# A change to a kernel

A Trainium2 kernel in Tile for eight cores. Each change is traced through the code before it is run; then its result is given, and at the end why.

## The inputs

From the reference program:

~~~python
D_MODEL = 1024
BATCH = 1
SEQ = 1024
DEPTH = 1
NSA_HEADS = 8
NSA_KV_GROUPS = 2
NSA_GROUP = NSA_HEADS // NSA_KV_GROUPS
NSA_HEAD_DIM = 64
ROPE_DIM = NSA_HEAD_DIM // 4
ROPE_THETA = 500000.0
CMP_BLOCK = 32
CMP_STRIDE = 16
CMP_HIDDEN = 256
SLC_BLOCK = 64
SLC_TOPK = 16
WINDOW = 512
Q_BLOCK = 128
RET_HEADS = 4
RET_QK_DIM = 128
RET_V_DIM = 256
RET_CHUNK = 128
RET_ROPE_THETA = 10000.0
D_FF = 2816
CONV_WIDTH = 3
EPS = 1e-6
NEG = -1e30
NSA_Q_W = NSA_HEADS * NSA_HEAD_DIM
NSA_KV_W = NSA_KV_GROUPS * NSA_HEAD_DIM
RET_QK_W = RET_HEADS * RET_QK_DIM
RET_V_W = RET_HEADS * RET_V_DIM
IN_SPLITS = (NSA_Q_W, 6 * NSA_KV_W, 3 * NSA_HEADS, RET_QK_W, RET_QK_W, RET_V_W, RET_V_W, 2 * D_MODEL)
IN_PROJ_W = sum(IN_SPLITS)
kernel_name = 'hybrid_nsa_retention_convffn'
_drawn_inputs = setup_float32
def setup_float32(seed: int = 0) -> dict:
    key = jax.random.key(0)
    ks = jax.random.split(key, 20)
    f32 = jnp.float32
    L = DEPTH
    def nrm(k, shape, fan_in):
        return jax.random.normal(k, shape, f32) * (fan_in ** -0.5)
    def gain(k, shape):
        return 1.0 + 0.02 * jax.random.normal(k, shape, f32)
    return {
        'x': jax.random.normal(ks[0], (BATCH, SEQ, D_MODEL), f32),
        'norm_mix_w': gain(ks[1], (L, D_MODEL)),
        'w_in': nrm(ks[2], (L, D_MODEL, IN_PROJ_W), D_MODEL),
        'cmp_pe_k': 0.02 * jax.random.normal(ks[3], (L, CMP_BLOCK, NSA_HEAD_DIM), f32),
        'cmp_w1_k': nrm(ks[4], (L, CMP_BLOCK * NSA_HEAD_DIM, CMP_HIDDEN), CMP_BLOCK * NSA_HEAD_DIM),
        'cmp_w2_k': nrm(ks[5], (L, CMP_HIDDEN, NSA_HEAD_DIM), CMP_HIDDEN),
        'cmp_pe_v': 0.02 * jax.random.normal(ks[6], (L, CMP_BLOCK, NSA_HEAD_DIM), f32),
        'cmp_w1_v': nrm(ks[7], (L, CMP_BLOCK * NSA_HEAD_DIM, CMP_HIDDEN), CMP_BLOCK * NSA_HEAD_DIM),
        'cmp_w2_v': nrm(ks[8], (L, CMP_HIDDEN, NSA_HEAD_DIM), CMP_HIDDEN),
        'w_nsa_branch': nrm(ks[9], (L, NSA_Q_W, D_MODEL), NSA_Q_W),
        'ret_gn_w': gain(ks[10], (L, RET_HEADS, RET_V_DIM)),
        'w_ret_branch': nrm(ks[11], (L, RET_V_W, D_MODEL), RET_V_W),
        'w_mix_out': nrm(ks[12], (L, D_MODEL, D_MODEL), D_MODEL),
        'norm_ffn_w': gain(ks[13], (L, D_MODEL)),
        'w_ffn_up': nrm(ks[14], (L, D_MODEL, 2 * D_FF), D_MODEL),
        'ffn_conv_w': nrm(ks[15], (L, CONV_WIDTH, 2 * D_FF), CONV_WIDTH),
        'ffn_conv_b': 0.01 * jax.random.normal(ks[16], (L, 2 * D_FF), f32),
        'w_ffn_down': nrm(ks[17], (L, D_FF, D_MODEL), D_FF),
        'norm_final_w': gain(ks[18], (D_MODEL,)),
    }
def setup_float32(seed=0):
    import zlib
    import numpy as np
    out = dict(_drawn_inputs(seed))
    spreads = {}
    factors = {'norm_mix_w': 3.577,
     'cmp_pe_k': 64.0,
     'cmp_pe_v': 64.0,
     'ret_gn_w': 8.0,
     'norm_ffn_w': 11.746,
     'ffn_conv_b': 24.031,
     'norm_final_w': 8.435}
    for name, (base, spread) in spreads.items():
        noise = np.random.default_rng([zlib.crc32(name.encode()), seed]).standard_normal(out[name].shape)
        drawn = base * np.exp(spread * noise) if base else spread * noise
        out[name] = jnp.asarray(drawn.astype(out[name].dtype))
    for name, factor in factors.items():
        out[name] = (out[name] * factor).astype(out[name].dtype)
    return out
def setup_inputs():
    return {k: jnp.asarray(v).astype(jnp.bfloat16) for k, v in setup_float32(0).items()}
~~~

## The kernel

This version passes the check below. Parts that the changes do not touch are left out, as marked.

~~~python
import numpy as np
import ml_dtypes
from contextlib import ExitStack
import concourse.bass as bass
import concourse.tile as tile
from concourse import mybir
from concourse.kernels.custom_comms.operand import get_peer_info
from concourse.libnrt import ArmIdentity
BF = mybir.dt.bfloat16
F32 = mybir.dt.float32
ACT = mybir.ActivationFunctionType
ALU = mybir.AluOpType
AX = mybir.AxisListType
NPBF = ml_dtypes.bfloat16
S = 1024
EPS = 1e-6
NEG = -1e30
FF = 352
GROUPS = [list(range(8))]
def input_shard_spec():
    q = ("core_b", "hbm")
    return {
        "cmp_w1_k": (None, None, q),
        "cmp_w1_v": (None, None, q),
        "cmp_w2_k": (None, q, None),
        "cmp_w2_v": (None, q, None),
    }
def _rope(dim, theta):
    half = dim // 2
    inv = np.power(np.float32(theta), -np.arange(half, dtype=np.float32) / half)
    ang = np.arange(S, dtype=np.float32)[:, None] * inv[None, :].astype(np.float32)
    return np.cos(ang).astype(np.float64), np.sin(ang).astype(np.float64)
# ... lines 33 to 57 left out
        ret[h, 0], ret[h, 1] = cr * qd, sr * qd
        ret[h, 2], ret[h, 3] = cr * kd, sr * kd
    pick = np.zeros((3, 3, S))
    for b in range(3):
        pick[b, b] = 1.0
    valid0 = (p >= 31).astype(np.float32)[:, None]
    return dict(
        ident=ident.astype(NPBF), masks=masks.astype(NPBF), cmp_ct=cmp_bias.T.astype(NPBF).copy(),
        rope_n=rope_n.astype(np.float32).copy(), ret=ret.reshape(8, 2 * 64, S).astype(NPBF),
        valid0=valid0, pick=pick.astype(NPBF),
    )
def _peer(arm, rank):
    want = arm.logical - arm.logical % 8 + rank
    node = arm.node_id_4
    dst = next(a for a in (ArmIdentity(node * 128 + k, n=256) for k in range(128)) if a.logical == want)
    return get_peer_info(arm.pa, dst.pa), get_peer_info(dst.pa, arm.pa)
def kernel(tc, ins, outs):
    nc = tc.nc
    T = {k: nc.inline_tensor(v, name="tab_" + k) for k, v in _tables().items()}
    x = ins["x"][0]
    w_in = ins["w_in"][0].rearrange("(k p) c -> p k c", p=128)
    out = outs[0][0]
    pid = nc.sync.snap(nc.sync.partition_id())
    grp = nc.sync.snap(pid // 4)
    rh = nc.sync.snap(pid // 2)
    rside = nc.sync.snap(pid % 2)
    gp2 = nc.gpsimd.snap((nc.gpsimd.partition_id() // 2) * 2)
    apid = nc.scalar.snap(nc.scalar.partition_id())
    vpid = nc.vector.snap(nc.vector.partition_id())
    vg4 = nc.vector.snap((vpid // 4) * 4)
    mm = nc.tensor.matmul
    V, A, PE = nc.vector, nc.scalar, nc.tensor
    D = nc.sync.dma_start
    DA = nc.scalar.dma_start
    K = tc.keep_in_program_order
    def KD(**k):
        return K(D(**k))
    def KA(**k):
        return K(DA(**k))
    es = ExitStack()
    with es:
        W = es.enter_context(tc.sbuf_pool(name="W", bufs=1))
        psA = es.enter_context(tc.psum_pool(name="psA", bufs=4))
        psB = es.enter_context(tc.psum_pool(name="psB", bufs=1))
        psC = es.enter_context(tc.psum_pool(name="psC", bufs=2))
        psD = es.enter_context(tc.psum_pool(name="psD", bufs=1))
        def bank(shape=(128, 512), dt=F32):
            return psA.tile(list(shape), dt, name="bank", tag="bank")
        def fbank(shape=(128, 512), dt=F32):
            return psB.tile(list(shape), dt, name="fbank", tag="fbank")
        def cbank(shape=(128, 512), dt=F32):
            return psC.tile(list(shape), dt, name="cbank", tag="cbank")
        def dbank(shape=(128, 512), dt=F32):
            return psD.tile(list(shape), dt, name="dbank", tag="dbank")
        streams = iter(range(100))
        def exchange(dst, src, pat, how, ns=3000):
            with tc.collective(replica_groups=GROUPS, shared_outs=[dst], sems=1, stream=next(streams)) as cc:
                (recv,) = cc.sems
                inc = cc.remote_dma_broadcast_einops(dst, src, remote_sem=recv, **{how: pat})
                cc.wait_inc(recv, inc, acquire=[dst], expected_ns=ns)
        def allgather(dst, src, ns=3000):
            exchange(dst, src, "R p f -> S p R f", "repeat", ns)
        def gather(pairs):
            with tc.collective(replica_groups=GROUPS, shared_outs=[d for d, _ in pairs], sems=len(pairs), stream=next(streams)) as cc:
                incs = [cc.remote_dma_broadcast_einops(d, s_, remote_sem=sem, repeat="R p f -> S p R f") for (d, s_), sem in zip(pairs, cc.sems)]
                for (d, _), sem, inc in zip(pairs, cc.sems, incs):
                    cc.wait_inc(sem, inc, acquire=[d], expected_ns=1000)
        def wt(shape, name, dt=BF, pool=None, **k):
            return (pool or W).tile(list(shape), dt, name=name, **k)
# ... lines 127 to 129 left out
        cmp_tc = msk[:, 768:1280].rearrange("p (i c) -> p i c", c=64)
        wret = wt([128, 8, 1024], "wret", tag="wret")
        wnsa = wt([128, 4, 1024], "wnsa")
        wmix = wt([128, 8, 1024], "wmix")
        wup = wt([128, 8, 2, FF], "wup")
        orT = wt([128, 8, 128], "orT")
        hTa = wt([128, 8, 4, 128], "hTa", tag="bigA")
        hTb = wt([128, 8, 4, 128], "hTb", tag="bigB")
        xT = wt([128, 8, 128], "xT")
        ones_bf = wt([128, 128], "ones_bf")
        cvec = wt([8, FF], "cvec")
        nvec = wt([8, 128], "nvec")
        cvT = wt([128, 3, 8], "cvT", F32)
# ... lines 143 to 150 left out
        X = half.enter_context(tc.sbuf_pool(name="X", bufs=3))
        E = early.enter_context(tc.sbuf_pool(name="E", bufs=1))
# ... lines 153 to 169 left out
        cmp_ct = wt([128, S], "cmp_ct", pool=S1)
        def wslice(dst, off, n):
            KD(out=dst, in_=w_in[:, :, bass.ds(off, n)])
        ks = wt([128, 4, 256], "ks", pool=S1)
        kw = wt([128, 4, 256], "kw", pool=S1)
# ... lines 175 to 177 left out
        V.memset(kc[:], 0.0)
        KD(out=xt[:], in_=x[bass.ds(pid * 128, 128), :])
        DA(out=ident[:], in_=T["ident"][:, :])
        DA(out=wnm[:], in_=ins["norm_mix_w"][0].rearrange("(k p) -> k p", p=128))
        for k in range(0, 8, 4):
            KD(out=wkv[:, k:k + 4], in_=w_in[:, k:k + 4, 512:1280])
        KD(out=tabk[:], in_=T["rope_n"][:, bass.ds(pid, 1), :])
        wslice(wq3[:, :, 0:64], pid * 64, 64)
        wslice(wq3[:, :, 64:192], pid * 128 + 2328, 128)
        with nc.allow_non_contiguous_dma(reason="three gate columns"):
            wslice(wq3[:, :, 192:195], pid * 3 + 1280, 3)
# ... lines 189 to 192 left out
        V.tensor_scalar(out=ssq[:], in0=ssq[:], scalar1=1.0 / 1024, scalar2=EPS, op0=ALU.mult, op1=ALU.add)
        nc.gpsimd.tensor_tensor(out=ssq[:], in0=ssq[:], in1=cneg[:, 0:1], op=ALU.pow)
        tp = cbank((128, 8), BF)
# ... lines 196 to 207 left out
        def hT(k, c):
            return (hTa, hTb)[k // 4][:, c * 4:(c + 1) * 4, k % 4, :]
        def hTt(k, i):
            return (hTa, hTb)[k // 4][:, i, k % 4, :]
# ... lines 212 to 214 left out
        KD(out=gate[0:1, 0:1], in_=hTa[0:1, 7, 0, 0:1])
        wslice(wqr[:], rside * 512 + rh * 128 + 1304, 128)
        KD(out=tabq[:], in_=T["rope_n"][:, :, :])
        KD(out=msk[:], in_=T["masks"][:, :])
        KD(out=ks[64:67], in_=T["pick"][1].rearrange("p (r t) -> p r t", r=4))
        KD(out=kw[64:67], in_=T["pick"][2].rearrange("p (r t) -> p r t", r=4))
        KD(out=kc[64:67, :], in_=T["pick"][0, :, 0:128])
        KD(out=gate[0:1, 2:3], in_=hTb[0:1, 7, 0, 0:1])
        KD(out=pe2[:, 0:64], in_=ins["cmp_pe_k"][0])
        KD(out=pe2[:, 64:128], in_=ins["cmp_pe_v"][0])
# ... lines 225 to 228 left out
        KD(out=tabr[0:64], in_=T["ret"][bass.ds(pid, 1), :, :].rearrange("o (a p) s -> p (o a) s", p=64))
        V.tensor_copy(out=tabr[64:128], in_=tabr[0:64])
        wslice(wgr[:], pid * 128 + 3352, 128)
        wslice(wgm[:], pid * 256 + 4376, 256)
        KD(out=gnwb[:], in_=ins["ret_gn_w"][0].rearrange("h e -> (h e)")[None, bass.ds(pid * 128, 128)].to_broadcast([128, 128]))
        KD(out=cmp_ct[:], in_=T["cmp_ct"][:, :])
        KD(out=valid0[:], in_=T["valid0"][:, :])
        KD(out=cvec[0:6, :], in_=ins["ffn_conv_w"][0].rearrange("j (g c) -> (j g) c", g=2)[:, bass.ds(pid * FF, FF)])
        KD(out=cvec[6:8, :], in_=ins["ffn_conv_b"][0].rearrange("(g c) -> g c", g=2)[:, bass.ds(pid * FF, FF)])
        KD(out=nvec[:], in_=ins["norm_ffn_w"][0].rearrange("(k p) -> k p", p=128))
        def rope16(buf, tab, shape):
            t1 = X.tile(list(shape) + [16], F32, name="rp1", bufs=2)
            t2 = X.tile(list(shape) + [16], F32, name="rp2", bufs=2)
            V.tensor_tensor(out=t1[:], in0=buf[..., 0:16], in1=tab[0], op=ALU.mult)
            V.tensor_tensor(out=t2[..., 0:8], in0=buf[..., 8:16], in1=tab[1], op=ALU.mult)
            V.tensor_tensor(out=t2[..., 8:16], in0=buf[..., 0:8], in1=tab[2], op=ALU.mult)
            V.tensor_tensor(out=buf[..., 0:16], in0=t1[:], in1=t2[:], op=ALU.add)
# ... lines 246 to 253 left out
        V.tensor_copy(out=kvs[:, :, 0, :], in_=p0[:, :, 2, :])
        V.tensor_copy(out=kvs[:, :, 1, :], in_=p1[:, :, 1, :])
# ... lines 256 to 265 left out
        tp = cbank((128, 2, 2, 128), BF)
# ... lines 267 to 269 left out
        V.tensor_copy(out=snd[:, :, 0:2, :], in_=tp[:])
# ... lines 271 to 279 left out
        for kk in range(2):
            for i in range(8):
                for k in range(kk * 4, kk * 4 + 4):
                    mm(pq[i // 2][:, i % 2, 0:195], lhsT=hTt(k, i), rhs=wq3[:, k, 0:195], start=(k == 0 and i % 2 == 0), stop=(k == 7), skip_group_check=True)
        for i in range(0, 8, 2):
            p = pq[i // 2]
# ... lines 286 to 293 left out
        marks = {}
        qk = wt([128, 2, S], "qk", pool=S1)
        qr, kr = qk[:, 0, :], qk[:, 1, :]
        qkm = wt([128, S], "qkm", pool=S1)
        def ret_rope(t1, t2, c):
            cs = slice(c * 512, (c + 1) * 512)
            p2 = bank()
            with tc.issue_after(marks["s1"].ins):
                mm(p2[:], lhsT=swap_r, rhs=t1[:], start=True, stop=False)
                mm(p2[:], lhsT=ident[:], rhs=t2[:], start=False, stop=True)
            A.copy(out=qkm[:, cs], in_=p2[:])
        def ret_proj():
            pend = []
            for c in range(2):
                p = (dbank, cbank)[c]()
                for k in range(8):
                    mm(p[:], lhsT=wqr[:, k, :], rhs=hT(k, c), start=(k == 0), stop=(k == 7))
                    yield
                raw = X.tile([128, 512], BF, name="raw")
                A.copy(out=raw[:], in_=p[:])
                cs = slice(c * 512, (c + 1) * 512)
                t1 = X.tile([128, 512], BF, name="t1")
                t2 = X.tile([128, 512], BF, name="t2")
                V.tensor_tensor(out=t1[:], in0=raw[:], in1=tabr[:, 1, cs], op=ALU.mult)
                V.tensor_tensor(out=t2[:], in0=raw[:], in1=tabr[:, 0, cs], op=ALU.mult)
                pend.append((t1, t2, c))
            for _ in range(10):
                yield
            ret_rope(*pend[0])
            yield
            ret_rope(*pend[1])
            with tc.collective(replica_groups=GROUPS, shared_outs=[qk[:]], sems=1, stream=next(streams)) as cc:
                (recv,) = cc.sems
                for arm in tc.SwitchCoreId([mybir.EngineType.Pool], n=256):
                    rank = arm.logical % 8
                    for r in (rank ^ 1, rank):
                        to, _ = _peer(arm, r)
                        cc.remote_dma(qk[:, rank % 2, :], qkm[:], remote_sem=recv, pid=to.peer_pid, routing_id=to.peer_routing_id, dma_engine_mask=to.peer_dma_mask)
                    total = sum(bin(_peer(arm, r)[1].peer_dma_mask).count("1") for r in (rank ^ 1, rank))
                    cc.wait_inc(recv, total, acquire=[qk[:]], expected_ns=3000)
            while True:
                yield
        cmpT = wt([128, S], "cmpT", pool=S1)
        vsw = wt([128, 8, 2, 65], "vsw", pool=S1)
        vc = wt([128, 65], "vc", pool=S1)
        V.memset(vc[:], 0.0)
        V.memset(vc[:, 64:65], 2.0)
        V.memset(vsw[:, :, :, 64:65], 2.0)
        def pick(a, rows=slice(0, 128)):
            return kvall[rows, :, a, :]
        V.tensor_copy(out=ks[0:64].rearrange("p a (r t) -> p (a r) t", t=128), in_=pick(0, slice(0, 64)))
        V.tensor_copy(out=kw[0:64].rearrange("p a (r t) -> p (a r) t", t=128), in_=pick(0, slice(64, 128)))
        A.copy(out=cmpT[:].rearrange("p (r t) -> p r t", r=8), in_=pick(1))
        A.copy(out=vsw[:, :, :, 0:64], in_=pick(2).rearrange("p r (b d) -> p r b d", b=2))
        ksf = ks[:].rearrange("p r t -> p (r t)")
        kwf = kw[:].rearrange("p r t -> p (r t)")
        rp = ret_proj()
        def step(g, n=1):
            for _ in range(n):
                next(g)
        def loads():
            for k in range(0, 8, 2):
                KA(out=wret[:, k:k + 2], in_=ins["w_ret_branch"][0].rearrange("(k p) c -> p k c", p=128)[:, k:k + 2, :])
                yield
            for k in range(0, 4, 2):
                KA(out=wnsa[:, k:k + 2], in_=ins["w_nsa_branch"][0].rearrange("(k p) c -> p k c", p=128)[:, k:k + 2, :])
                yield
            for k in range(0, 8, 2):
                KA(out=wmix[:, k:k + 2], in_=ins["w_mix_out"][0].rearrange("(k p) c -> p k c", p=128)[:, k:k + 2, :])
                yield
            up_src = ins["w_ffn_up"][0].rearrange("(k p) (g c) -> p k g c", p=128, g=2)
            for k in range(0, 8, 4):
                for g in range(2):
                    KA(out=wup[:, k:k + 4, g], in_=up_src[:, k:k + 4, g, bass.ds(apid * FF, FF)])
                    yield
            while True:
                yield
        ld = loads()
        grs = wt([128, 8, 128], "grs", pool=S1)
        gms = wt([128, 2, 8, 128], "gms", pool=S1)
        gnwh = wt([128, 128], "gnwh", pool=S1)
        V.tensor_scalar(out=gnwh[:], in0=gnwb[:], scalar1=0.5, scalar2=None, op0=ALU.mult)
        def filler():
            for h in range(2):
                p = fbank((128, 4, 128))
                for z in range(4):
                    for k in range(8):
                        mm(p[:, z, :], lhsT=hTt(k, h * 4 + z), rhs=wgr[:, k, :], start=(k == 0), stop=(k == 7))
                        if k % 4 == 3:
                            yield
                th = X.tile([128, 4, 128], BF, name="th", bufs=2)
                A.activation(out=th[:], in_=p[:], func=ACT.Tanh, scale=0.5)
                gc = X.tile([128, 4, 128], BF, name="gc", bufs=2)
                g1 = X.tile([128, 4, 128], BF, name="g1", bufs=2)
                A.copy(out=gc[:], in_=p[:])
                V.scalar_tensor_tensor(out=g1[:], in0=th[:], scalar=1.0, in1=gc[:], op0=ALU.add, op1=ALU.mult)
                V.tensor_tensor(out=grs[:, h * 4:h * 4 + 4, :], in0=g1[:], in1=gnwh[:].rearrange("p (o f) -> p o f", o=1).to_broadcast([128, 4, 128]), op=ALU.mult)
            for g in range(2):
                for c in range(2):
                    p = (fbank, dbank)[c * g]()
                    for k in range(8):
                        mm(p[:], lhsT=wgm[:, k, g * 128:(g + 1) * 128], rhs=hT(k, c), start=(k == 0), stop=(k == 7))
                        yield
                    A.activation(out=gms[:, g, c * 4:c * 4 + 4, :], in_=p[:].rearrange("p (s t) -> p s t", t=128), func=ACT.Tanh, scale=0.5)
            while True:
                yield
        fl_ = [filler()]
        def fill(n=1):
            for _ in range(n):
                next(fl_[0])
        mx = wt([128, 8, 3, 2], "mx", F32, pool=S1)
        nmx = wt([128, 8, 67], "nmx", pool=S1)
# ... lines 406 to 408 left out
        def s1(i):
            q = qz[:, i * 128:(i + 1) * 128]
            jobs = []
            for b, key in ((1, ksf), (2, kwf)):
                blocks = list(range(0 if b == 1 else max(0, i - 4), i + 1))
                for n, a in enumerate(range(0, len(blocks), 4)):
                    bl = blocks[a:a + 4]
                    if b == 2 and len(blocks) == 5:
                        bl = blocks[0:3] if n == 0 else blocks[3:5]
                    def job(bl=bl, b=b, key=key, n=n):
                        p = bank()
                        wdt = 128 * len(bl)
                        masks = [(bi, m_diag) for bi in range(len(bl)) if bl[bi] == i]
                        if b == 2 and i - 4 in bl:
                            masks.append((bl.index(i - 4), m_far))
                        marks["s1"] = mm(p[:, 0:wdt], lhsT=q, rhs=key[:, bl[0] * 128:bl[0] * 128 + wdt], start=True, stop=not masks)
                        for z, (bi, m_) in enumerate(masks):
                            mm(p[:, bi * 128:(bi + 1) * 128], lhsT=ident[:], rhs=m_, start=False, stop=(z == len(masks) - 1))
                        V.reduce_max(out=mx[:, i, b, n:n + 1], in_=p[:, 0:wdt], axis=AX.X)
                    jobs.append(job)
            return jobs
        def s1c(i):
            with tc.high_priority():
                q = qz[:, i * 128:(i + 1) * 128]
                p = cbank((128, 64))
                mm(p[:], lhsT=q, rhs=kc[:, 0:64], start=True, stop=False)
                mm(p[:], lhsT=ident[:], rhs=cmp_tc[:, i, :], start=False, stop=True)
                V.reduce_max(out=mx[:, i, 0, 0:1], in_=p[:], axis=AX.X)
        def put_max(h0):
            with tc.high_priority():
                V.tensor_reduce(out=mx1[:, h0:h0 + 4, :], in_=mx[:, h0:h0 + 4], axis=AX.X, op=ALU.max)
                V.tensor_scalar(out=nmx[:, h0:h0 + 4, 64:67], in0=mx1[:, h0:h0 + 4, :], scalar1=-1.0, scalar2=None, op0=ALU.mult)
                p = cbank((67, 512))
                for z in range(4):
                    marks["max"] = mm(p[:, z * 128:(z + 1) * 128], lhsT=nmx[:, h0 + z, :], rhs=ident[:], start=True, stop=True)
                V.tensor_copy(out=qa[64:67, h0 * 128:h0 * 128 + 512], in_=p[64:67, :])
        def s2(c):
            jobs = []
            for j in range(8):
                for b, key, P in ((1, ksf, Ps), (2, kwf, Pw)):
# ... lines 449 to 452 left out
                    def job(b=b, key=key, P=P, j=j, lo=lo, hi=hi):
                        p = bank()
                        masks = []
                        if lo == j * 128:
                            masks.append((0, m_diagT))
                        if b == 2 and (j + 4) * 128 >= lo and (j + 5) * 128 <= hi:
                            masks.append(((j + 4) * 128 - lo, m_farT))
                        marks["s2"] = mm(p[:, 0:hi - lo], lhsT=key[:, j * 128:(j + 1) * 128], rhs=qa[:, lo:hi], start=True, stop=not masks)
                        for z, (o, m_) in enumerate(masks):
                            mm(p[:, o:o + 128], lhsT=ident[:], rhs=m_, start=False, stop=(z == len(masks) - 1))
                        A.activation(out=P[j][:, lo - j * 128:hi - j * 128], in_=p[:, 0:hi - lo], func=ACT.Exp, scale=0.125)
                    jobs.append(job)
            def jobc():
                p = bank()
                mm(p[:], lhsT=kc[:], rhs=qa[:, c * 512:(c + 1) * 512], start=True, stop=False)
                mm(p[:], lhsT=ident[:], rhs=cmp_ct[:, c * 512:(c + 1) * 512], start=False, stop=True)
                A.activation(out=Pc[:, c * 512:(c + 1) * 512], in_=p[:], func=ACT.Exp, scale=0.125)
            return [jobc] + jobs
# ... lines 471 to 473 left out
        def pv(i):
            p = (cbank if i < 4 else bank)((128, 3, 65))
            for b, P, lo in ((1, Ps, 0), (2, Pw, max(0, i - 4))):
                for j in range(lo, i + 1):
                    with tc.issue_after(marks["s2"].ins):
                        mm(p[:, b, :], lhsT=P[j][:, (i - j) * 128:(i - j + 1) * 128], rhs=vsw[:, j, b - 1, :], start=(j == lo), stop=(j == i))
            with tc.issue_after(marks["s2"].ins):
                mm(p[:, 0, :], lhsT=Pc[:, i * 128:(i + 1) * 128], rhs=vc[:], start=True, stop=True)
            V.reciprocal(out=rec[:, i, :], in_=p[:, :, 64])
            V.scalar_tensor_tensor(out=coef[:, i, :], in0=gt[:, i, :], scalar=1.0, in1=rec[:, i, :], op0=ALU.add, op1=ALU.mult)
            if i == 0:
                V.tensor_tensor(out=coef[:, 0, 0:1], in0=coef[:, 0, 0:1], in1=valid0[:], op=ALU.mult)
            oa = X.tile([128, 64], F32, name="oa")
            if True:
                V.tensor_scalar(out=oa[:], in0=p[:, 0, 0:64], scalar1=coef[:, i, 0:1], scalar2=None, op0=ALU.mult)
            V.scalar_tensor_tensor(out=oa[:], in0=p[:, 1, 0:64], scalar=coef[:, i, 1:2], in1=oa[:], op0=ALU.mult, op1=ALU.add)
            V.scalar_tensor_tensor(out=oas[:, i, :], in0=p[:, 2, 0:64], scalar=coef[:, i, 2:3], in1=oa[:], op0=ALU.mult, op1=ALU.add)
        oret = wt([128, 8, 128], "oret", F32, pool=S1)
        st6 = wt([128, 8, 6], "st6", F32, pool=S1)
# ... lines 493 to 495 left out
        def retention():
            for n in range(9):
                if n < 8:
                    ns = slice(n * 128, (n + 1) * 128)
                    p = bank((128, 128))
                    mm(p[:], lhsT=kr[:, ns], rhs=qr[:, ns], start=True, stop=True)
                    scs[n] = X.tile([128, 128], BF, name="sc")
                    V.tensor_tensor(out=scs[n][:], in0=p[:], in1=causal01, op=ALU.mult)
                    if n < 7:
                        pk = cbank((128, 128), BF)
                        PE.transpose(pk[:], kr[:, ns], ident[:])
                        krts[n] = X.tile([128, 128], BF, name="krt")
                        A.copy(out=krts[n][:], in_=pk[:])
                yield
                if n:
                    m = n - 1
                    ms = slice(m * 128, (m + 1) * 128)
                    po = bank((128, 128))
                    mm(po[:], lhsT=scs[m][:], rhs=vr[:, m, :], start=True, stop=(m == 0))
                    if m < 7:
                        mm(state[:], lhsT=krts[m][:], rhs=vr[:, m, :], start=(m == 0), stop=(m == 6), skip_group_check=True)
                    if m:
                        mm(po[:], lhsT=qr[:, ms], rhs=sbfs[m][:], start=False, stop=True)
                    if m < 7:
                        sbfs[m + 1] = X.tile([128, 128], BF, name="sbf")
                        A.copy(out=sbfs[m + 1][:], in_=state[:])
                    yield
                    V.bn_stats(out=st6[:, m, :], in_=po[:])
                    A.copy(out=oret[:, m, :], in_=po[:])
                    V.bn_aggr(out=stats[:, m, :], in_=st6[:, m, :])
            while True:
                yield
        hb = wt([128, 64], "hb", F32, pool=S1)
        g1 = wt([128, 64], "cg1", F32, pool=S1)
# ... lines 530 to 533 left out
        def compress():
# ... lines 535 to 538 left out
            for l in range(32):
                mm(ph[:, 0:63], lhsT=w1[:, l, :], rhs=cmpT[:, l:l + 62 * 16 + 1:16], start=(l == 0), stop=(l == 31), skip_group_check=True)
            for l in range(32):
                mm(ph[:, 63:64], lhsT=w1[:, l, :], rhs=peT[:, l:l + 1], start=(l == 0), stop=(l == 31), skip_group_check=True)
            V.tensor_copy(out=g1[:], in_=ph[:])
            V.tensor_scalar(out=hb[:], in0=g1[:], scalar1=g1[:, 63:64], scalar2=None, op0=ALU.add)
            V.tensor_tensor(out=g1[:], in0=hb[:], in1=hb[:], op=ALU.mult)
            V.tensor_scalar(out=g1[:], in0=g1[:], scalar1=0.044715, scalar2=1.0, op0=ALU.mult, op1=ALU.add)
            V.tensor_tensor(out=g1[:], in0=g1[:], in1=hb[:], op=ALU.mult)
            A.activation(out=g2[:], in_=g1[:], func=ACT.Tanh, scale=0.7978845608028654)
            V.tensor_scalar(out=hb[:], in0=hb[:], scalar1=0.5, scalar2=None, op0=ALU.mult)
            V.scalar_tensor_tensor(out=hid[:], in0=g2[:], scalar=1.0, in1=hb[:], op0=ALU.add, op1=ALU.mult)
            step(rp, 4)
            pc = cbank((128, 64))
            mm(pc[:], lhsT=w2[:], rhs=hid[:], start=True, stop=True)
            V.tensor_copy(out=csend[:], in_=pc[:])
            allgather(call[:], csend[:], 0)
# ... lines 556 to 563 left out
            for job in s1(i):
                job()
                step(rp, 1 if job is None else 2)
            if i == 2:
                compress()
        stall = wt([128, 8, 16], "stall", F32, pool=S1)
        pw = []
        sth = wt([128, 2, 8], "sth", F32, pool=S1)
        def group_stats():
            V.tensor_scalar(out=sth[:, 0, :], in0=stats[:, :, 0], scalar1=-0.5, scalar2=None, op0=ALU.mult)
            V.tensor_scalar(out=sth[:, 1, :], in0=stats[:, :, 1], scalar1=0.5, scalar2=0.5 * EPS, op0=ALU.mult, op1=ALU.add)
            allgather(stall[:], sth[:].rearrange("p a b -> p (a b)"), 0)
        mean = wt([128, 8], "mean", F32, pool=S1)
        var = wt([128, 8], "var", F32, pool=S1)
        dif = wt([128, 8], "dif", F32, pool=S1)
        st2 = wt([128, 2, 2, 8], "st2", F32, pool=S1)
        def group_norm():
            G = nc.gpsimd
            G.tensor_copy(out=st2[:].rearrange("p r a b -> p r (a b)"), in_=stall[:, bass.ds(gp2, 2), :])
            G.tensor_tensor(out=dif[:], in0=st2[:, 0, 0, :], in1=st2[:, 1, 0, :], op=ALU.subtract)
            G.tensor_tensor(out=dif[:], in0=dif[:], in1=dif[:], op=ALU.mult)
            G.tensor_tensor(out=var[:], in0=st2[:, 0, 1, :], in1=st2[:, 1, 1, :], op=ALU.add)
            G.tensor_tensor(out=var[:], in0=var[:], in1=dif[:], op=ALU.add)
            G.tensor_tensor(out=var[:], in0=var[:], in1=cneg[:], op=ALU.pow)
            G.tensor_tensor(out=mean[:], in0=st2[:, 0, 0, :], in1=st2[:, 1, 0, :], op=ALU.add)
            pw.append(G.tensor_tensor(out=mean[:], in0=mean[:], in1=var[:], op=ALU.mult))
        rt = retention()
        for z, job in enumerate(s1(4) + s1(5)):
            job()
            step(rp, 1)
            if z % 2:
                fill(1)
        step(rp, 8)
        for z, job in enumerate(s1(6) + s1(7)):
            job()
            step(rt, 2)
            fill(1)
            if z % 2:
                next(ld)
        step(rt, 20)
        group_stats()
        early.close()
        L = half.enter_context(tc.sbuf_pool(name="L", bufs=1, reuse_waits="tile"))
        Ps = [wt([128, S - 128 * j], f"Ps{j}", pool=L) for j in range(8)]
        Pw = [wt([128, min(640, S - 128 * j)], f"Pw{j}", pool=L) for j in range(8)]
        Pc = wt([128, S], "Pc", pool=L)
        cs_ = wt([128, 64], "cs_", pool=S1)
        with tc.high_priority():
            with nc.allow_low_precision(reason="bf16 operand of the next matmul"):
                V.tensor_reduce(out=cs_[:], in_=call[:, bass.ds(vg4, 4), :].rearrange("p r c -> p c r"), axis=AX.X, op=ALU.add)
            V.tensor_copy(out=kc[0:64, 0:63], in_=cs_[0:64, 0:63])
            tp = cbank((64, 128), BF)
            PE.transpose(tp[:], cs_[:], ident[:])
            V.tensor_copy(out=vc[0:63, 0:64], in_=tp[0:63, 64:128])
        fill(8)
        for i in range(8):
            s1c(i)
            if i % 3 == 0:
                next(ld)
        fill(2)
        put_max(0)
        fill(4)
        put_max(4)
        fill(2)
        group_norm()
        ors = wt([128, 8, 128], "ors", pool=L)
        orx = wt([128, 8, 128], "orx")
        for z, job in enumerate(s2(0) + s2(1)):
            job()
            if z % 3 == 2:
                fill(1)
            if z % 2 == 0 and z < 16:
                i = z // 2
                on = X.tile([128, 128], BF, name="on")
                V.tensor_scalar(out=on[:], in0=oret[:, i, :], scalar1=var[:, i:i + 1], scalar2=mean[:, i:i + 1], op0=ALU.mult, op1=ALU.add)
                V.tensor_tensor(out=ors[:, i, :], in0=on[:], in1=grs[:, i, :], op=ALU.mult)
            if z == 15:
                exchange(orx[:], ors[:], "R p S f -> S p R f", "rearrange")
            if z >= 11 and z % 2 and z < 19:
                pv((z - 11) // 2)
            if z in (21, 23, 25):
                pv((z - 13) // 2)
            if z < 12:
                next(ld)
        pv(7)
        for _ in range(12):
            next(ld)
        oax = wt([128, 8, 64], "oax")
        exchange(oax[:], oas[:], "R p S f -> S p R f", "rearrange")
        fill(40)
        gm = wt([128, 8, 2, 128], "gm")
        exchange(gm[:], gms[:], "R p g S f -> S p R g f", "rearrange", 1000)
        gmf = gm[:].rearrange("p r g t -> p (r g) t")
        tp = cbank((128, 4, 8), BF)
        for a in range(3):
            n = min(128, FF - a * 128)
            PE.transpose(tp[0:n, a, :], cvec[:, a * 128:a * 128 + n], ident[0:8, 0:8])
        PE.transpose(tp[:, 3, :], nvec[:], ident[0:8, 0:8])
        A.copy(out=cvT[:, 0:2], in_=tp[:, 0:2])
        A.copy(out=cvT[0:96, 2], in_=tp[0:96, 2])
        A.copy(out=wnf[:], in_=tp[:, 3])
        for k in range(8):
            A.activation(out=wup[:, k], in_=wup[:, k], func=ACT.Copy, scale=wnf[:, k:k + 1])
        pas, pbs = [], []
        for z in range(2):
            tp = cbank((128, 4, 128), BF)
            for k in range(4):
                PE.transpose(tp[:, k, :], orx[:, z * 4 + k, :], ident[:])
            V.tensor_copy(out=orT[:, z * 4:z * 4 + 4, :], in_=tp[:])
        for z in range(2):
            pb = bank((128, 4, 128))
            for c in range(4):
                c0 = (z * 4 + c) * 128
                for k in range(8):
                    mm(pb[:, c, :], lhsT=wret[:, k, c0:c0 + 128], rhs=orT[:, k, :], start=(k == 0), stop=(k == 7))
            pbs.append(pb)
        mbs = []
        mbb = wt([128, 4, 4, 128], "mbb", F32, tag="bigB")
        for z in range(2):
            mb = mbb[:, z]
            V.scalar_tensor_tensor(out=mb, in0=gmf[:, 8 + z * 4:12 + z * 4, :], scalar=1.0, in1=pbs[z][:], op0=ALU.add, op1=ALU.mult)
            mbs.append(mb)
        oaT = wt([128, 4, 128], "oaT")
        tp = cbank((128, 4, 128), BF)
        oaf = oax[:].rearrange("p r f -> p (r f)")
        for k in range(4):
            PE.transpose(tp[:, k, :], oaf[:, k * 128:(k + 1) * 128], ident[:])
        V.tensor_copy(out=oaT[:], in_=tp[:])
        for z in range(2):
            pa = bank((128, 4, 128))
            for c in range(4):
                c0 = (z * 4 + c) * 128
                for k in range(4):
                    mm(pa[:, c, :], lhsT=wnsa[:, k, c0:c0 + 128], rhs=oaT[:, k, :], start=(k == 0), stop=(k == 3))
            pas.append(pa)
        half.close()
        S2 = es.enter_context(tc.sbuf_pool(name="S2", bufs=1, reuse_waits="tile"))
        X = es.enter_context(tc.sbuf_pool(name="X2", bufs=3, reuse_waits="tile"))
        wfin = wt([128, 1024], "wfin", pool=S2)
        wdn = [wt([128, 8, 1024], f"wdn{j}", pool=S2) for j in range(3)]
        dn_src = ins["w_ffn_down"][0].rearrange("(r q) c -> q r c", q=FF)
        def load_down(j):
            n = min(128, FF - j * 128)
            for r in range(0, 8, 2):
                KD(out=wdn[j][0:n, r:r + 2, :], in_=dn_src[j * 128:j * 128 + n, r:r + 2, :])
        mT = wt([128, 8, 128], "mT", pool=S2)
        for z in range(2):
            ma = X.tile([128, 4, 128], F32, name="ma", bufs=2)
            V.scalar_tensor_tensor(out=ma[:], in0=gmf[:, z * 4:z * 4 + 4, :], scalar=1.0, in1=pas[z][:], op0=ALU.add, op1=ALU.mult)
            V.tensor_tensor(out=mT[:, z * 4:z * 4 + 4, :], in0=ma[:], in1=mbs[z], op=ALU.add)
        x1 = wt([128, 8, 128], "x1", pool=S2)
        x1all = [wt([128, 8, 4, 128], f"x1all{z}", tag=("bigA", "bigB")[z]) for z in range(2)]
        pss = dbank((128, 128))
        sqs = []
        def add_sq(z):
            for c in range(2):
                k = z * 2 + c
                mm(pss[:], lhsT=ones_bf[:], rhs=sqs[z][:, c, :], start=(k == 0), stop=(k == 7), skip_group_check=True)
        pairs = []
        px = [cbank((128, 4, 128)) for _ in range(2)]
        for c in range(8):
            for k in range(4):
                mm(px[c // 4][:, c % 4, :], lhsT=wmix[:, k, c * 128:(c + 1) * 128], rhs=mT[:, k, :], start=(k == 0 and c % 4 == 0), stop=False, skip_group_check=True)
        for z in range(4):
            p = px[z // 2][:, (z % 2) * 2:(z % 2) * 2 + 2, :]
            for c in range(z * 2, z * 2 + 2):
                for k in range(4, 8):
                    mm(px[c // 4][:, c % 4, :], lhsT=wmix[:, k, c * 128:(c + 1) * 128], rhs=mT[:, k, :], start=False, stop=(k == 7), skip_group_check=True)
            x1q = X.tile([128, 2, 128], BF, name="x1q", bufs=4)
            V.scalar_tensor_tensor(out=x1[:, z * 2:z * 2 + 2, :], in0=p, scalar=0.5, in1=xT[:, z * 2:z * 2 + 2, :], op0=ALU.mult, op1=ALU.add)
            A.activation(out=x1q[:], in_=x1[:, z * 2:z * 2 + 2, :], func=ACT.Square)
            sqs.append(x1q)
            if z:
                add_sq(z - 1)
            pairs.append((x1all[z // 2][:, :, (z % 2) * 2:(z % 2) * 2 + 2, :].rearrange("p r k t -> p r (k t)"), x1[:, z * 2:z * 2 + 2, :].rearrange("p k t -> p (k t)")))
        add_sq(3)
        rs = wt([128, 128], "rs", F32, pool=S2)
        rsall = wt([128, 8, 128], "rsall", F32, pool=S2)
        V.tensor_scalar(out=rs[:], in0=pss[:], scalar1=1.0 / 1024, scalar2=EPS, op0=ALU.mult, op1=ALU.add)
        V.reciprocal(out=rs[:], in_=rs[:])
        A.activation(out=rs[:], in_=rs[:], func=ACT.Sqrt)
        gather(pairs + [(rsall[:], rs[:])])
        KD(out=gate[0:1, 1:2], in_=x1all[1][0:1, 7, 0, 0:1])
        load_down(0)
        load_down(1)
        load_down(2)
        KD(out=wfin[:], in_=ins["norm_final_w"][None, :].to_broadcast([128, 1024]))
        act = [wt([128, 8, 128], f"act{j}", pool=S2) for j in range(3)]
        actx = [wt([128, 8, 128], f"actx{j}", pool=S2) for j in range(3)]
        for j in range(3):
            n = min(128, FF - j * 128)
            cvs = []
            for g in range(2):
                u = X.tile([128, 1026], BF, name="u", bufs=2)
                K(V.memset(u[:, 0:2], 0.0))
                pp = [bank(), bank()]
                for z in range(2):
                    if j == 0:
                        for k in range(z * 4, z * 4 + 4):
                            for c in range(2):
                                mm(pp[c][0:n], lhsT=wup[:, k, g, j * 128:j * 128 + n], rhs=x1all[k // 4][:, c * 4:c * 4 + 4, k % 4, :], start=(k == 0), stop=(k == 7))
                    else:
                        c = z
                        for k in range(8):
                            mm(pp[c][0:n], lhsT=wup[:, k, g, j * 128:j * 128 + n], rhs=x1all[k // 4][:, c * 4:c * 4 + 4, k % 4, :], start=(k == 0), stop=(k == 7))
                for c in range(2):
                    V.tensor_tensor(out=u[0:n, 2 + c * 512:514 + c * 512], in0=pp[c][0:n], in1=rsall[0:n, c * 4:c * 4 + 4, :].rearrange("p r t -> p (r t)"), op=ALU.mult)
                t = X.tile([128, S], F32, name="t", bufs=2)
                A.activation(out=t[0:n], in_=u[0:n, 2:1026], func=ACT.Identity, scale=cvT[0:n, j, 4 + g:5 + g], bias=cvT[0:n, j, 6 + g:7 + g])
                V.scalar_tensor_tensor(out=t[0:n], in0=u[0:n, 1:1025], scalar=cvT[0:n, j, 2 + g:3 + g], in1=t[0:n], op0=ALU.mult, op1=ALU.add)
                V.scalar_tensor_tensor(out=t[0:n], in0=u[0:n, 0:1024], scalar=cvT[0:n, j, g:g + 1], in1=t[0:n], op0=ALU.mult, op1=ALU.add)
                cvs.append(t)
            sg = X.tile([128, S], BF, name="sg", bufs=1)
            A.activation(out=sg[0:n], in_=cvs[0][0:n], func=ACT.Silu)
# ... lines 778 to 780 left out
        for n in range(2):
            for k in range(4):
                mm(po[n][:, k * 128:(k + 1) * 128], lhsT=x1[:, n * 4 + k, :], rhs=ident[:], start=(k == 0), stop=False, skip_group_check=True)
        for j in range(3):
            m = min(128, FF - j * 128)
            for r, n in [(r, n) for r in range(8) for n in range(2)] if j < 2 else [(r, n) for n in range(2) for r in range(8)]:
                    mm(po[n][:], lhsT=actx[j][0:m, r, :], rhs=wdn[j][0:m, r, n * 512:(n + 1) * 512], start=False, stop=(j == 2 and r == 7), skip_group_check=True)
        fs = wt([128, 2], "fs", F32, pool=S2)
        fr = wt([128, 1], "fr", F32, pool=S2)
        fo = wt([128, 1024], "fo", pool=S2)
        fall = wt([128, 8, 1024], "fall", tag="wret")
        for n in range(2):
            junk2 = X.tile([128, 512], BF, name="junk2", bufs=1)
            A.activation(out=junk2[:], in_=po[n][:], func=ACT.Square, accum_out=fs[:, n:n + 1])
        V.tensor_tensor(out=fr[:], in0=fs[:, 0:1], in1=fs[:, 1:2], op=ALU.add)
        V.tensor_scalar(out=fr[:], in0=fr[:], scalar1=1.0 / 1024, scalar2=EPS, op0=ALU.mult, op1=ALU.add)
        nc.gpsimd.tensor_tensor(out=fr[:], in0=fr[:], in1=cneg[:, 0:1], op=ALU.pow)
        for n in range(2):
            V.scalar_tensor_tensor(out=fo[:, n * 512:(n + 1) * 512], in0=po[n][:], scalar=fr[:], in1=wfin[:, n * 512:(n + 1) * 512], op0=ALU.mult, op1=ALU.mult)
        NP = 4
        pc_ = [slice(n * 1024 // NP, (n + 1) * 1024 // NP) for n in range(NP)]
        with tc.collective(replica_groups=GROUPS, shared_outs=[fall[:]], sems=NP, stream=next(streams)) as cc:
            for arm in tc.SwitchCoreId([mybir.EngineType.Pool], n=256):
                rank = arm.logical % 8
                to, _ = _peer(arm, 0)
                for n in range(NP):
                    cc.remote_dma(fall[:, rank, pc_[n]], fo[:, pc_[n]], remote_sem=cc.sems[n], pid=to.peer_pid, routing_id=to.peer_routing_id, dma_engine_mask=to.peer_dma_mask)
                if rank == 0:
                    total = sum(bin(_peer(arm, r)[1].peer_dma_mask).count("1") for r in range(8))
                    for n in range(NP):
                        cc.wait_inc(cc.sems[n], total, acquire=[fall[:, :, pc_[n]]])
        for n in range(NP):
            D(out=out.rearrange("(r p) f -> p r f", p=128)[:, :, pc_[n]], in_=fall[:, :, pc_[n]], cond=(pid == 0))
~~~

## The check

Each version is built for the chip and then run in the instruction-level simulator with its race detector on. The run must end, and the outputs must be finite and agree with the reference within bounds. A version can fail by a data race, a semaphore race, a deadlock, NaN or inf, wrong values, a read of memory that it has not written, or a refusal by the build. The simulator fills memory that was never written with NaN and refuses most reads of bytes that still belong to an earlier tile. Tile gives a tile its slot at its first write; tiles of one tag take their slots in the order in which the code first writes them, while other ready work may be reordered; a deadlock over slots is found when the kernel is built.

## Change 1, to the kernel above

~~~diff
--- before.py
+++ after.py
@@ -82,7 +82,6 @@
     rh = nc.sync.snap(pid // 2)
     rside = nc.sync.snap(pid % 2)
     gp2 = nc.gpsimd.snap((nc.gpsimd.partition_id() // 2) * 2)
-    apid = nc.scalar.snap(nc.scalar.partition_id())
     vpid = nc.vector.snap(nc.vector.partition_id())
     vg4 = nc.vector.snap((vpid // 4) * 4)
     mm = nc.tensor.matmul
@@ -351,24 +350,24 @@
         def step(g, n=1):
             for _ in range(n):
                 next(g)
-        def loads():
-            for k in range(0, 8, 2):
-                KA(out=wret[:, k:k + 2], in_=ins["w_ret_branch"][0].rearrange("(k p) c -> p k c", p=128)[:, k:k + 2, :])
-                yield
-            for k in range(0, 4, 2):
-                KA(out=wnsa[:, k:k + 2], in_=ins["w_nsa_branch"][0].rearrange("(k p) c -> p k c", p=128)[:, k:k + 2, :])
-                yield
-            for k in range(0, 8, 2):
-                KA(out=wmix[:, k:k + 2], in_=ins["w_mix_out"][0].rearrange("(k p) c -> p k c", p=128)[:, k:k + 2, :])
-                yield
+        pace = wt([1, 32], "pace")
+        def later_loads():
+            chunks = []
+            for k in range(8):
+                chunks.append((wret[:, k], ins["w_ret_branch"][0].rearrange("(k p) c -> p k c", p=128)[:, k, :], wret[0:1, k, 0:1]))
+            for k in range(4):
+                chunks.append((wnsa[:, k], ins["w_nsa_branch"][0].rearrange("(k p) c -> p k c", p=128)[:, k, :], wnsa[0:1, k, 0:1]))
+            for k in range(8):
+                chunks.append((wmix[:, k], ins["w_mix_out"][0].rearrange("(k p) c -> p k c", p=128)[:, k, :], wmix[0:1, k, 0:1]))
             up_src = ins["w_ffn_up"][0].rearrange("(k p) (g c) -> p k g c", p=128, g=2)
-            for k in range(0, 8, 4):
-                for g in range(2):
-                    KA(out=wup[:, k:k + 4, g], in_=up_src[:, k:k + 4, g, bass.ds(apid * FF, FF)])
-                    yield
-            while True:
-                yield
-        ld = loads()
+            for k in range(8):
+                chunks.append((wup[:, k], up_src[:, k, :, bass.ds(pid * FF, FF)], wup[0:1, k, 0, 0:1]))
+            KD(out=pace[0:1, 30:31], in_=qk[0:1, 0, 0:1])
+            KD(out=pace[0:1, 31:32], in_=qk[0:1, 1, 0:1])
+            for n, (dst, src, _) in enumerate(chunks):
+                if n > 1:
+                    KD(out=pace[0:1, n:n + 1], in_=chunks[n - 2][2])
+                KD(out=dst, in_=src)
         grs = wt([128, 8, 128], "grs", pool=S1)
         gms = wt([128, 2, 8, 128], "gms", pool=S1)
         gnwh = wt([128, 128], "gnwh", pool=S1)
@@ -588,6 +587,7 @@
             G.tensor_tensor(out=mean[:], in0=st2[:, 0, 0, :], in1=st2[:, 1, 0, :], op=ALU.add)
             pw.append(G.tensor_tensor(out=mean[:], in0=mean[:], in1=var[:], op=ALU.mult))
         rt = retention()
+        later_loads()
         for z, job in enumerate(s1(4) + s1(5)):
             job()
             step(rp, 1)
@@ -598,8 +598,6 @@
             job()
             step(rt, 2)
             fill(1)
-            if z % 2:
-                next(ld)
         step(rt, 20)
         group_stats()
         early.close()
@@ -618,8 +616,6 @@
         fill(8)
         for i in range(8):
             s1c(i)
-            if i % 3 == 0:
-                next(ld)
         fill(2)
         put_max(0)
         fill(4)
@@ -643,11 +639,7 @@
                 pv((z - 11) // 2)
             if z in (21, 23, 25):
                 pv((z - 13) // 2)
-            if z < 12:
-                next(ld)
         pv(7)
-        for _ in range(12):
-            next(ld)
         oax = wt([128, 8, 64], "oax")
         exchange(oax[:], oas[:], "R p S f -> S p R f", "rearrange")
         fill(40)
@@ -681,14 +673,15 @@
         mbb = wt([128, 4, 4, 128], "mbb", F32, tag="bigB")
         for z in range(2):
             mb = mbb[:, z]
-            V.scalar_tensor_tensor(out=mb, in0=gmf[:, 8 + z * 4:12 + z * 4, :], scalar=1.0, in1=pbs[z][:], op0=ALU.add, op1=ALU.mult)
+            last = V.scalar_tensor_tensor(out=mb, in0=gmf[:, 8 + z * 4:12 + z * 4, :], scalar=1.0, in1=pbs[z][:], op0=ALU.add, op1=ALU.mult)
             mbs.append(mb)
         oaT = wt([128, 4, 128], "oaT")
         tp = cbank((128, 4, 128), BF)
         oaf = oax[:].rearrange("p r f -> p (r f)")
         for k in range(4):
             PE.transpose(tp[:, k, :], oaf[:, k * 128:(k + 1) * 128], ident[:])
-        V.tensor_copy(out=oaT[:], in_=tp[:])
+        with tc.issue_after(last.ins):
+            V.tensor_copy(out=oaT[:], in_=tp[:])
         for z in range(2):
             pa = bank((128, 4, 128))
             for c in range(4):
@@ -709,8 +702,9 @@
         mT = wt([128, 8, 128], "mT", pool=S2)
         for z in range(2):
             ma = X.tile([128, 4, 128], F32, name="ma", bufs=2)
-            V.scalar_tensor_tensor(out=ma[:], in0=gmf[:, z * 4:z * 4 + 4, :], scalar=1.0, in1=pas[z][:], op0=ALU.add, op1=ALU.mult)
-            V.tensor_tensor(out=mT[:, z * 4:z * 4 + 4, :], in0=ma[:], in1=mbs[z], op=ALU.add)
+            with tc.issue_after(last.ins):
+                V.scalar_tensor_tensor(out=ma[:], in0=gmf[:, z * 4:z * 4 + 4, :], scalar=1.0, in1=pas[z][:], op0=ALU.add, op1=ALU.mult)
+            last = V.tensor_tensor(out=mT[:, z * 4:z * 4 + 4, :], in0=ma[:], in1=mbs[z], op=ALU.add)
         x1 = wt([128, 8, 128], "x1", pool=S2)
         x1all = [wt([128, 8, 4, 128], f"x1all{z}", tag=("bigA", "bigB")[z]) for z in range(2)]
         pss = dbank((128, 128))
~~~

### Trace

1. The diff in order.
 - `apid` is removed; the scalar queue no longer reads the core id.
 - `loads()`, which issued on the Activation queue with `KA`, becomes `later_loads()`, which issues on the Sync queue with `KD`. A new tile `pace` of shape [1, 32] in pool `W` appears. Touched: `wret`, `wnsa`, `wmix`, `wup`, and reads of `qk`.
 - `later_loads()` is called once, after `rt = retention()`.
 - Four `next(ld)` sites go.
 - `last` is bound to the `mbb` products on Vector; the `oaT` copy and the `ma` products get `issue_after(last.ins)`.

2. Names. `apid` was read only in `bass.ds(apid * FF, FF)`, and that line goes; `pid` is a Sync snap and `KD` is `K(D(...))` on Sync, so the register belongs to the issuing engine. `ld` is left in no printed line: its definition and all four uses are deleted together.

3. Chunks by hand. There are 8 + 4 + 8 + 8 = 28.
 - n = 0 fills `wret[:, 0]`, with no gate; n = 1 fills `wret[:, 1]`.
 - n = 2 writes `pace[0:1, 2:3]` from `wret[0:1, 0, 0:1]`, then fills `wret[:, 2]`.
 - n = 12 reads `wnsa[0:1, 2, 0:1]`, since chunk 10 is `wnsa` k = 2, and fills `wmix[:, 0]`.
 - n = 27 reads `wup[0:1, 5, 0, 0:1]` and fills `wup[:, 7]`.
 - `pace` columns are 2 to 27 plus 30 and 31: distinct and inside 32.
 - `wret`, `wnsa` and `wmix` receive every k. For `wup`, k = 0..7 with both g, destination [128, 2, 352], source `up_src[:, k, :, pid*352 : +352]` of the same shape. No byte the old loader filled is missed.

4. Operand legality. The gates are SBUF-to-SBUF copies of one 2-byte element on partition 0, both sides bf16, so no cast arises; the Trainium skill (DMA: Bandwidth & Descriptors) ties a cast to GpSimd issue, and Sync is therefore allowed. `wret[0:1, k, 0:1]` and `pace[0:1, n:n+1]` are both [1, 1], and so is `wup[0:1, k, 0, 0:1]`. The row of 352 elements in `wup` is contiguous.

5. Does each gate read after its chunk has landed? Same-queue issue is not enough: the Trainium skill's DMA page says two DMAs through one engine are unordered for a read after a write and that the completion semaphore gives the order. The gate names bytes of the tile that chunk n-2 writes, so the tracked read-after-write adds that wait. The same tracking orders the matmuls on `wret`, `wnsa` and `wmix`, and the in-place `A.activation(out=wup[:, k], ...)`, behind their loads.

6. Who writes `qk` before `KD(out=pace[0:1, 30:31], in_=qk[0:1, 0, 0:1])`? The printed writer is the collective at the end of `ret_proj`: `cc.remote_dma(qk[:, rank % 2, :], qkm[:], ...)`, with `acquire=[qk[:]]`. Both halves come from ranks of a pair, so both gate bytes are covered once it is traced.

 Calls to `next(rp)` needed: 8 + 8 yields for the projections, 10 for the delay, 1 after the first `ret_rope`; the 28th call runs the second rope and the collective.

 Calls printed before `later_loads()`: the loop with `step(rp, 1 if job is None else 2)`. If it covers i = 0..3, each `s1(i)` gives two jobs (at i = 3, four blocks make one chunk in each branch), so 8 jobs make 16 calls. `compress()` adds 4. That is 20.

 Eight more calls would have to come from the left-out lines 556 to 563 or 535 to 538. Lines 556 to 563 also hold the head of this loop. Nothing printed fixes either the range or another `step`.

7. What follows in each case? With 28 or more calls reached, the collective precedes the gate in program order and the acquire orders it. With only 20, calls 21 to 28 fall in the `s1(4) + s1(5)` loop, which makes exactly eight; the gate would be traced before any write of `qk`, and would read bytes never written. The deciding lines are left out, so this stays an open exposure and not a demonstrated fault.

8. Could the Sync queue stall something the `qk` exchange needs? The exchange is issued from Pool and depends on `wqr`, `tabr`, `hTa`, `hTb` and `swap_r`. The printed loads of `wqr` and `tabr` stand earlier on Sync. Later Sync work is the `gate` read of `x1all`, `load_down`, `wfin` and the output; none feeds `qk`. No cycle arises.

9. Slots. `fall` shares tag `wret` and is first written in the last collective, after the `wret` matmuls; the gate reads of `wret` precede `wnsa` loads that the kernel needs anyway, so the release is reachable. `pace` has its own tag and grows pool `W` by 64 bytes of data before padding; the total cannot be formed from the printed lines.

10. The `issue_after` edges. First, `last` is the z = 1 product into `mbb`, needing `gm`, `pbs` and the `bigB` slot freed by `hTb`. Readers of `hTb` are projections, the filler, drained by `fill(40)`, and the copy of `hTb[0:1, 7, 0, 0:1]` into `gate`; none needs `oaT`. The `oaT` copy behind it then feeds `pas`.
 In the `ma` loop, z = 0 waits on that product; `last` becomes the z = 0 `mT` sum; z = 1 waits on that. All are Vector instructions in source order, so no edge points backwards. `pas` takes two of the four `bank` slots and `pbs` two. `ma` has two buffers. The `cbank` tile `tp` is read by the delayed copy, and the next `cbank` requests are `px`, later in source; nothing in the chain up to `last` needs a `cbank` slot first requested after `tp`.

11. Removed blocks. The Activation queue loses only loads and its read of the core id; the waits of the loads are generated from the tile accesses, so no hand-written increment loses its partner.

12. Weighing. Loads, gates, edges and slots close on printed lines. The riskiest new access is the read of `qk[0:1, 0, 0:1]`; it is closed by `cc.wait_inc(recv, total, acquire=[qk[:]], ...)` provided 28 steps precede it, of which 20 can be counted and the rest lies in left-out lines. The forecast is a pass, held weakly; if it fails, the first fault would be a read of `qk` before it is written.

Verdict before the run: it passes the check (chance of passing: 58 in 100).

### Result

The version read memory that it had not written, or went out of bounds.

~~~text
concourse.bass_interp.WorkerFailure: Worker process crashed during simulation: 1 (exit code 1), 2 (exit code 1), 3 (exit code 1), 4 (exit code 1), 5 (exit code 1), 6 (exit code 1), 7 (exit code 1), 8 (exit code 1)
Worker 1 raised RuntimeError: Attempt to read data for sbuf tensor qk_387 (id: 63) accessed memory that's uninitialized
(The other workers' errors are in this exception's `raised`, and on stderr.)
~~~

## Trying a fix

Step 7 found it: worker 1's uninitialized `qk_387` (id 63) is its exposed case, where `later_loads()` traces its `qk` gates before the collective. The repair must trace the gates after that collective; `step(rp, 8)` precedes `retention`'s reads of `qk`.

~~~diff
--- before.py
+++ after.py
@@ -588,5 +588,4 @@
             pw.append(G.tensor_tensor(out=mean[:], in0=mean[:], in1=var[:], op=ALU.mult))
         rt = retention()
-        later_loads()
         for z, job in enumerate(s1(4) + s1(5)):
             job()
@@ -595,4 +594,5 @@
                 fill(1)
         step(rp, 8)
+        later_loads()
         for z, job in enumerate(s1(6) + s1(7)):
             job()
~~~

After the eight jobs of `s1(4) + s1(5)` and `step(rp, 8)`, at least 16 more calls of `rp` have been made, and the next loop already reads `qk` in the passing kernel. Both gates therefore wait on `acquire=[qk[:]]`. No tile is added and no Sync load is crossed. The risk left is a second fault in the 28 chunks or the `issue_after` edges, which the crash may have hidden; the trace found none. Chance of passing: 86 in 100.

The patched version passed the check.

The run confirms that the later call removes the refused read and that the chunk gates and `issue_after` edges pass; the patched version was not run on a chip. The patch cures the fault and keeps the whole change. The `qk` gates already headed the loader on Sync, so it gives up only the place before the eight jobs. Whether a call between that loop and `step(rp, 8)` would also pass rests on left-out lines.

## Why change 1 failed

The two `qk` gates were traced before the collective that fills `qk`. `cc.wait_inc` executes nothing by default, and of this core's reads and writes of the `acquire=` buffers only the later ones wait, so nothing held the gates. Before the change, `retention` held the first printed reads of `qk`, below `step(rp, 8)`. On a chip (not run) the stale element would land in `pace`, which no printed instruction reads, so the pacing on `qk` would be lost but no value changed: only the checker objects.

The trace in hindsight. Step 7 derived the failure, "the gate would be traced before any write of `qk`", and then left it as "an open exposure". Step 12 turned it into a pass by calling the read "closed by `cc.wait_inc(recv, total, acquire=[qk[:]], ...)` provided 28 steps precede it", although only 20 had been counted. Its claim that "Loads, gates, edges and slots close on printed lines" is false for the two `qk` gates, and step 9 had already said that the total of pool `W` cannot be formed from those lines.

The printed code pointed the other way. With those 20 calls, which assume that the loop whose head is left out covers i = 0..3 and that the left-out lines hold no other `step`, the eight jobs of `s1(4) + s1(5)` with `step(rp, 1)` bring the count to exactly 28, and `step(rp, 8)` follows as a margin; the loop's calls would be idle if the collective had already run. The failing version calls `later_loads()` above both, and the patched version calls it below both. The chunk indices and the `bank` and `ma` counts recount correctly.

To carry over. When a change adds a read of a buffer that a generator's collective fills, count the `next` calls made before the read in program order against the yields before the collective. An `acquire=` holds only accesses that come after the `cc.wait_inc`.
